# A change to a kernel

A Trainium2 kernel in Tile. Each change is traced through the code before it is run; then its result is given, and at the end why.

## The inputs

From the reference program:

~~~python
D_MODEL = 1024
BATCH = 1
SEQ = 256
DEPTH = 2
N_MIXERS = 2
N_POOL_LAYERS = (DEPTH + 1) // 2
N_MOBA_LAYERS = DEPTH // 2
POOL_WINDOWS = (2, 4, 8, 16)
N_POOL_GROUPS = len(POOL_WINDOWS)
POOL_GROUP = D_MODEL // N_POOL_GROUPS
HEAD_DIM = 64
N_HEADS = D_MODEL // HEAD_DIM
MOBA_BLOCK = 256
MOBA_TOPK = 3
Q_CHUNK = 128
NUM_BUCKETS = 32
MAX_DISTANCE = 1024
D_FF = 4 * D_MODEL
EPS = 1e-6
kernel_name = "hybrid_pool_moba_adaln_block"
_drawn_inputs = setup_inputs
def setup_inputs(seed: int = 0) -> dict:
    key = jax.random.key(seed)
    ks = jax.random.split(key, 16)
    f32 = jnp.float32
    D = D_MODEL
    nrm = lambda k, shape, s: jax.random.normal(k, shape, f32) * s
    return {
        "x": nrm(ks[0], (BATCH, SEQ, D), 1.0),
        "c": nrm(ks[1], (BATCH, D), 1.0),
        "rel_bias": nrm(ks[2], (NUM_BUCKETS, N_HEADS), 0.5),
        "w_mod": nrm(ks[3], (DEPTH, D, 6 * D), 0.5 * D ** -0.5),
        "b_mod": nrm(ks[4], (DEPTH, 6 * D), 0.02),
        "norm_mix": 1.0 + nrm(ks[5], (DEPTH, D), 0.02),
        "norm_mlp": 1.0 + nrm(ks[6], (DEPTH, D), 0.02),
        "w_pool": nrm(ks[7], (N_POOL_LAYERS, N_POOL_GROUPS, POOL_GROUP, POOL_GROUP), POOL_GROUP ** -0.5),
        "pool_scale": 1.0 + nrm(ks[8], (N_POOL_LAYERS, D), 0.05),
        "w_qkv": nrm(ks[9], (N_MOBA_LAYERS, D, 3 * D), D ** -0.5),
        "w_o": nrm(ks[10], (N_MOBA_LAYERS, D, D), D ** -0.5),
        "w_up": nrm(ks[11], (DEPTH, D, D_FF), D ** -0.5),
        "w_down": nrm(ks[12], (DEPTH, D_FF, D), D_FF ** -0.5),
        "norm_final": 1.0 + nrm(ks[13], (D,), 0.02),
    }
def setup_inputs(seed=0):
    import zlib
    import numpy as np
    out = dict(_drawn_inputs(seed))
    spreads = {}
    factors = {'norm_mix': 8.0,
     'norm_mlp': 4.482,
     'pool_scale': 4.186,
     'norm_final': 7.333,
     'rel_bias': 5.39}
    for name, (base, spread) in spreads.items():
        noise = np.random.default_rng([zlib.crc32(name.encode()), seed]).standard_normal(out[name].shape)
        drawn = base * np.exp(spread * noise) if base else spread * noise
        out[name] = __import__('jax').numpy.asarray(drawn.astype(out[name].dtype))
    for name, factor in factors.items():
        out[name] = (out[name] * factor).astype(out[name].dtype)
    return out
~~~

## The kernel

This version passes the check below. Parts that the changes do not touch are left out, as marked.

~~~python
from collections import deque
from contextlib import ExitStack
import concourse.bass as bass
import concourse.tile as tile
from concourse import mybir
from concourse._compat import with_exitstack
F32 = mybir.dt.float32
F32R = mybir.dt.float32r
AF = mybir.ActivationFunctionType
ALU = mybir.AluOpType
AX = mybir.AxisListType
PSUM = bass.MemoryType.PSUM
P = 128
S = 256
D = 1024
KD = D // P
FF = 4 * D
KF = FF // P
H = 16
DH = 64
NP = H // 2
WINDOWS = (2, 4, 8, 16)
PAD = 8
EPS = 1e-6
NBUCKET = 32
REV = P - 1 + S
MASKED = -1e30
TPC = 16
HALF = TPC // 2
LO = S + 2
V_BMOD = 0
V_NMIX = V_BMOD + 2 * 6 * KD
V_NMLP = V_NMIX + 2 * KD
V_PSC = V_NMLP + 2 * KD
V_NF = V_PSC + KD
V_C = V_NF + KD
V_RC = V_C + KD
V_ID = V_RC + 4 * 16
V_PICK = V_ID + P
V_ALL = V_PICK + 32
GROUPS = (3, 2, 1, 0)
PAIRS = {f"sh{j}": ((0, 1, j), (0, 0, j)) for j in range(4)}
# ... lines 43 to 45 left out
BY_VECTOR = {"g10", "shift1", "shift2"}
G_UP0, G_UP1, G_QKV, G_WO = 14, 4, 4, 5
def k_major_first(ns, kt, g):
    return [(n, k) for k in range(kt) for n in ns[:g]] + [(n, k) for n in ns[g:] for k in range(kt)]
UP_ORDER = [k_major_first(list(range(KF)), KD, g) for g in (G_UP0, G_UP1)]
DN_ORDER = k_major_first(list(range(KD)), KF, 0)
QKV_SEQ = [(0, 0), (0, 1)]
for _p in range(1, NP):
    QKV_SEQ += [(_p, 0), (_p, 1), (_p - 1, 2)]
QKV_SEQ += [(NP - 1, 2)]
QKV_ORDER = k_major_first([3 * p + j for p, j in QKV_SEQ], KD, G_QKV)
WO_ORDER = k_major_first(list(range(KD)), KD, G_WO)
UP_STEPS = KF * KD // HALF
DN_STEPS = UP_STEPS
QKV_STEPS = 3 * NP * KD // HALF
WO_STEPS = KD * KD // HALF
STEP_DN0 = UP_STEPS
STEP_QKV = STEP_DN0 + DN_STEPS
STEP_WO = STEP_QKV + QKV_STEPS
STEP_UP1 = STEP_WO + WO_STEPS
STEP_DN1 = STEP_UP1 + UP_STEPS
N_STEPS = STEP_DN1 + DN_STEPS
def spread(first, last, n):
    return [first + (last - first) * i // n for i in range(n)]
LATE_MODS = [(0, 5, 0), (1, 1, 0), (0, 5, 1), (1, 1, 1), (0, 5, 2), (1, 1, 2), (0, 5, 3), (1, 1, 3)]
LATE_MODS += [(1, m, j) for m in (0, 2, 4, 3, 5) for j in range(4)]
LATE_STEPS = (
    spread(17, STEP_DN0, 4)
    + spread(STEP_DN0, STEP_QKV - 2, 12)
    + spread(STEP_QKV + 7, STEP_WO - 1, 8)
    + spread(STEP_DN1 - 4, STEP_DN1 + 18, 4)
)
AHEAD = 3
PAIR_GAP = 8
N2_AT, N3_AT = 16, 18
RAW_BUFS = 5
N_NORMED, NORMED_AT, NORMED_GAP = 16, 30, 11
HEAD_STEPS = 12
def load_order():
    order = []
    def pair(name):
        order.extend(("c", name, i) for i in range(2))
    for j in GROUPS:
        pair(f"sh{j}")
        order.append(("p", j))
    pair("g32")
    pair("g10")
    pair("mlp0")
    order.extend([("w0a",), ("w0b",), ("w", 1)])
    order.extend([("m", 0, 4, 1), ("c", "shift1", 0), ("w", 2), ("w", 3), ("m", 0, 4, 2), ("c", "shift2", 0)])
    order.extend([("w", 4), ("m", 0, 4, 3), ("m", 0, 3, 3), ("w", 5)])
    late = 0
    for h in range(HEAD_STEPS - AHEAD, N_STEPS):
        while late < len(LATE_STEPS) and LATE_STEPS[late] <= h:
            order.append(("m",) + LATE_MODS[late])
            late += 1
        if (h + AHEAD) % 2 == 0 and h + AHEAD < N_STEPS:
            order.append(("w", (h + AHEAD) // 2))
    return order
LOADS = load_order()
# ... lines 106 to 118 left out
):
    nc = tc.nc
    const = ctx.enter_context(tc.tile_pool(name="const", bufs=1))
    raw_p = ctx.enter_context(tc.tile_pool(name="raw", bufs=RAW_BUFS))
    split_p = ctx.enter_context(tc.tile_pool(name="split", bufs=AHEAD + 1))
    xp = ctx.enter_context(tc.tile_pool(name="xp", bufs=1))
    act = ctx.enter_context(tc.tile_pool(name="act", bufs=1))
    tmp = ctx.enter_context(tc.tile_pool(name="tmp", bufs=2))
    dram = ctx.enter_context(tc.tile_pool(name="dram", bufs=1, space=bass.MemoryType.DRAM))
    ps = ctx.enter_context(tc.tile_pool(name="ps", bufs=8, space=PSUM))
    ctx.enter_context(tc.manual_schedule())
    def bank(name):
        return ps.tile([P, 512], F32, tag="ps", name=name)
    def al_tile(shape, name, dt=F32):
        return act.tile(shape, dt, tag="al", bufs=KF, name=name)
    def hl_tile(name):
        return act.tile([P, 2 * S + 4], F32R, tag="hl", bufs=KD, name=name)
    loaded = {}
    n_issued = [0]
    def raw_tile(name):
        return raw_p.tile([P, TPC * P], F32, tag="raw", name="raw_" + name)
    def issue():
        i = n_issued[0]
        if i == len(LOADS):
            return
        n_issued[0] += 1
        key = LOADS[i]
        half = HALF * P
        if key[0] == "p":
            t = al_tile([P, 4 * P], f"wp{key[1]}")
            nc.sync.dma_start(t, w_pool[0][:, key[1] * 4 * P : (key[1] + 1) * 4 * P])
        elif key[0] == "w0a":
            t = loaded["w", 0] = raw_tile("w_0")
            nc.sync.dma_start(t[:, :half], w_all[0][:, :half])
        elif key[0] == "w0b":
            t = loaded["w", 0]
            nc.sync.dma_start(t[:, half:], w_all[0][:, half:])
        else:
            if key[0] == "c":
                layer, m, j = PAIRS[key[1]][key[2]]
                src = w_mod[layer, m * 4 + j]
            else:
                src = w_mod[key[1], key[2] * 4 + key[3]] if key[0] == "m" else w_all[key[1]]
            t = raw_tile("_".join(str(a) for a in key))
            nc.sync.dma_start(t, src)
        loaded[key] = t
        if n_issued[0] < len(LOADS) and LOADS[n_issued[0]][0] in ("p", "w0b"):
            issue()
    vec = const.tile([P, V_ALL], F32, name="vec")
    nc.sync.dma_start(vec, small)
    x = xp.tile([P, KD, S], F32, name="x")
    xs = [x[:, k] for k in range(KD)]
    nc.scalar.dma_start(x, xT.rearrange("p (a b) -> p a b", a=KD))
    for _ in range(RAW_BUFS):
        issue()
    ident = vec[:, V_ID : V_ID + P]
    pick = vec[:, V_PICK : V_PICK + 32]
    rc = vec[:, V_RC : V_RC + 64].rearrange("p (a b) -> p a b", a=4)
    ones = const.tile([P, 1], F32, name="ones")
    nc.vector.memset(ones, 1.0)
    epsc = const.tile([P, 1], F32, name="epsc")
    nc.vector.memset(epsc, EPS)
    warm = const.tile([P, 1], F32, name="warm")
    nc.scalar.activation(warm, ones, AF.Silu)
    ccol = const.tile([P, KD], F32, name="ccol")
    nc.scalar.activation(ccol, vec[:, V_C : V_C + KD], AF.Silu)
    nc.scalar.activation(warm, ones, AF.Sqrt)
    cact = const.tile([P, D], F32, name="cact")
    rb = const.tile([NBUCKET, H], F32, name="rb")
    nc.gpsimd.dma_start(rb, rel_bias)
    oh = const.tile([NBUCKET, S], F32, name="oh")
    nc.gpsimd.dma_start(oh, onehot)
    brow = const.tile([H, REV], F32, name="brow")
    nc.gpsimd.memset(brow[:, : P - 1], MASKED)
    ready = deque()
    def split_hi(h, between=None):
        raw = loaded["w", h // 2][:, h % 2 * HALF * P : (h % 2 + 1) * HALF * P]
        hi = split_p.tile([P, HALF * P], F32R, tag="whi", name=f"w{h}_hi")
        if between is None:
            nc.scalar.copy(hi, raw)
        else:
            a = HALF // 2 * P
            nc.scalar.copy(hi[:, :a], raw[:, :a])
            between()
            nc.scalar.copy(hi[:, a:], raw[:, a:])
        return raw, hi
    def split_lo(h, raw, hi):
        lo = split_p.tile([P, HALF * P], F32R, tag="wlo", name=f"w{h}_lo")
        nc.vector.tensor_sub(lo, raw, hi.bitcast(F32))
        if h % 2 == 1:
            issue()
        ready.extend((hi[:, t * P : (t + 1) * P], lo[:, t * P : (t + 1) * P]) for t in range(HALF))
    def split(h):
        if h < N_STEPS:
            split_lo(h, *split_hi(h))
    def mm_wide(b, w, hl, start, stop):
        hi, lo = w
        nc.tensor.matmul(b, hi, hl[:, : 2 * S], start=start, stop=False)
        nc.tensor.matmul(b[:, S:], lo, hl[:, :S], start=False, stop=stop)
    def mm_sum(dst, w, xh, xl, start, stop):
        hi, lo = w
        nc.tensor.matmul(dst, hi, xh, start=start, stop=False)
        nc.tensor.matmul(dst[:, :S], hi, xl, start=False, stop=False)
        nc.tensor.matmul(dst, lo, xh, start=False, stop=stop)
    def mm_sums(todo):
        for i in range(3):
            for dst, w, xh, xl, start, stop in todo:
                nc.tensor.matmul(
                    dst, w[i // 2], xl if i == 1 else xh, start=start and i == 0, stop=stop and i == 2
                )
    mods = {(i, m): const.tile([P, KD], F32, name=f"mod{i}_{m}") for i in range(2) for m in range(6)}
    known = set()
    def mod_bias(layer, m, j):
        b0 = V_BMOD + (layer * 6 + m) * KD + 2 * j
        return vec[:, b0 : b0 + 2]
    def mod_dve(key, a):
        layer, m, j = key
        raw = loaded[("m",) + key].rearrange("p (a b) -> p a b", a=2)
        dst = mods[layer, m][:, 2 * j : 2 * j + 2]
        nc.vector.scalar_tensor_tensor(
            raw[:, a], raw[:, a], 1.0, cact, op0=ALU.mult, op1=ALU.mult, accum_out=dst[:, a : a + 1]
        )
        if a == 1:
            nc.vector.tensor_add(dst, dst, mod_bias(*key))
            known.add(key)
            issue()
    def pair_mm(name, i, region):
# ... lines 246 to 248 left out
        cols = slice(0, 64) if whole else slice(0, P)
# ... lines 250 to 257 left out
    def pair_out(name, i, region, tiles=(0, 1)):
        key = PAIRS[name][i]
        layer, m, j = key
        base = 0 if name in BY_VECTOR else 64 * i
        for a in tiles:
            t = tmp.tile([P, 32], F32, tag="pk", bufs=4, name="pk")
            nc.vector.scalar_tensor_tensor(
                t, region[:, base + a * 32 : base + (a + 1) * 32], mod_bias(*key)[:, a : a + 1], pick,
                op0=ALU.add, op1=ALU.mult, accum_out=mods[layer, m][:, 2 * j + a : 2 * j + a + 1],
            )
        known.add(key)
    def mod(*key):
        for a in range(2):
            mod_dve(key, a)
            yield
    junk = [bank("junk")]
    fill = act.tile([P, 2, S], F32, tag="T", bufs=NP, name="fill")[:, 0]
    nc.vector.memset(fill, 1.0)
    def keep_warm(n):
        for _ in range(n):
            nc.tensor.matmul(junk[0][:, :S], fill[:, :P], fill, start=True, stop=True)
    def weave(*streams):
        streams = list(streams)
        while streams:
            for g in list(streams):
                try:
                    next(g)
                except StopIteration:
                    streams.remove(g)
    def gain(layer, m, v0, g, j0=0, j1=KD):
        assert all((layer, m, j) in known for j in range(j0 // 2, j1 // 2))
        v = v0 + layer * KD
        nc.vector.scalar_tensor_tensor(
            g[:, j0:j1], mods[layer, m][:, j0:j1], 1.0, vec[:, v + j0 : v + j1], op0=ALU.add, op1=ALU.mult
        )
    def modv(layer, m, k=None):
        assert all((layer, m, j) in known for j in (range(4) if k is None else (k // 2,))), (layer, m)
        return mods[layer, m]
    class Rms:
        def __init__(self, name):
            self.name = name
            self.bank = None
            self.sq = {}
            self.acc = None
        def square(self, k):
            if k == 0:
                t = self.acc = xp.tile([P, S], F32, tag="ssq", bufs=1, name=f"{self.name}_acc")
            else:
                t = self.sq[k] = tmp.tile([P, S], F32, tag="sq", bufs=3, name=f"{self.name}_sq{k}")
            nc.scalar.activation(t, xs[k], AF.Square)
        def fold(self, k):
            if k > 0:
                nc.vector.tensor_add(self.acc, self.acc, self.sq.pop(k))
        def sums(self, sq, stop):
            first = self.bank is None
            if first:
                self.bank = bank(f"{self.name}_rms")
            for t in range(2):
                nc.tensor.matmul(
                    self.bank[:, t : t + 1], sq[:, t * P : (t + 1) * P], ones, start=first and t == 0, stop=stop,
                    skip_group_check=True,
                )
        def total(self):
            return self.bank[:, :2]
        def rstd(self):
            n = self.name
            total = self.total()
            s = tmp.tile([P, 2], F32, tag="s", name=f"{n}_s")
            nc.scalar.activation(s, total, AF.Sqrt, scale=1.0 / D, bias=epsc)
            v = tmp.tile([P, 2], F32, tag="v", name=f"{n}_v")
            nc.vector.tensor_scalar(v, total, -0.5 / D, -0.5 * EPS, op0=ALU.mult, op1=ALU.add)
            y = tmp.tile([P, 2], F32, tag="y", name=f"{n}_y")
            nc.vector.reciprocal(y, s)
            q = tmp.tile([P, 2], F32, tag="q", name=f"{n}_q")
            nc.vector.tensor_mul(q, y, y)
            nc.vector.tensor_mul(q, q, v)
            self.r = tmp.tile([P, 2], F32, tag="r", name=f"{n}_r")
            nc.vector.scalar_tensor_tensor(self.r, q, 1.5, y, op0=ALU.add, op1=ALU.mult)
        def spread(self):
            for t in range(2):
                nc.tensor.matmul(
                    self.bank[:, S + t * P : S + (t + 1) * P], self.r[:, t : t + 1].to_broadcast([P, P]), ident,
                    start=True, stop=True,
                )
            return self.bank[:, S : 2 * S]
        def to_sbuf(self):
            R = tmp.tile([P, S], F32, tag="R", name=f"{self.name}_R")
            nc.scalar.copy(R, self.bank[:, S : 2 * S])
            return R
    class WideRms(Rms):
        def sums(self, sq, stop):
            first = self.bank is None
            if first:
                self.bank = bank(f"{self.name}_rms")
            nc.tensor.matmul(self.bank[:, :S], fill[:, :P], sq, start=first, stop=stop)
        def total(self):
            own = tmp.tile([P, 2], F32, tag="own", name=f"{self.name}_own")
            for t in range(2):
                d = tmp.tile([P, S], F32, tag="sq", bufs=3, name=f"{self.name}_d{t}")
                nc.vector.scalar_tensor_tensor(
                    d[:, :P], self.bank[:, t * P : (t + 1) * P], 1.0, ident, op0=ALU.mult, op1=ALU.mult,
                    accum_out=own[:, t : t + 1],
                )
            return own
    def scaled(k, R, name):
        t = al_tile([P, S], f"{name}_xr{k}")
        nc.vector.tensor_mul(t, xs[k], R)
        return t
    def unnormed(name, k, gs):
        t = hl_tile(f"{name}_raw{k}")
        nc.scalar.activation(t[:, :S], xs[k], AF.Copy, scale=gs[:, k : k + 1])
        nc.vector.scalar_tensor_tensor(
            t[:, LO : LO + S], xs[k], gs[:, k : k + 1], t[:, :S].bitcast(F32), op0=ALU.mult, op1=ALU.subtract
        )
        return t
    def shift_columns(t, k, sh):
        nc.scalar.copy(t[:, S : S + 1], sh[:, k : k + 1])
        nc.vector.tensor_sub(t[:, S + 1 : LO], sh[:, k : k + 1], t[:, S : S + 1].bitcast(F32))
    def unnormed_out(b, R, name):
        u = tmp.tile([P, S], F32, tag="u", bufs=5, name=f"{name}_u")
        nc.vector.tensor_mul(u, b[:, :S], R)
        e = tmp.tile([P, 1], F32, tag="b", bufs=4, name=f"{name}_b")
        nc.vector.tensor_reduce(e, b[:, S:LO], axis=AX.X, op=ALU.add)
        return u, e
    def residual(b, k, gate):
        t = tmp.tile([P, S], F32, tag="rt", name="rt")
        nc.scalar.activation(t, b[:, S:], AF.Copy, scale=gate[:, k : k + 1])
        nc.vector.tensor_add(t, t, xs[k])
        nc.vector.scalar_tensor_tensor(xs[k], b[:, :S], gate[:, k : k + 1], t, op0=ALU.mult, op1=ALU.add)
    def residual_sum(src, k, gate):
        nc.vector.scalar_tensor_tensor(xs[k], src, gate[:, k : k + 1], xs[k], op0=ALU.mult, op1=ALU.add)
    rms = Rms("n0")
    sq = [al_tile([P, 2, S], f"n0_sq{i}") for i in range(4)]
    keep_warm(13)
    for i in range(4):
        nc.scalar.activation(sq[i], x[:, 2 * i : 2 * i + 2], AF.Square)
    pms = [bank("pma"), bank("pmb")]
    region = {}
    for i, name in enumerate(["sh3", "sh2", "sh1", "sh0", "g32", ("g10", 0), ("g10", 1), "mlp0"]):
        region[name] = pms[i % 2][:, i // 2 * P : (i // 2 + 1) * P]
    nc.vector.tensor_add(sq[0], sq[0], sq[1])
# ... lines 399 to 403 left out
    gs = const.tile([P, KD], F32, name="gs0_1")
    def pad_tile(name, clear):
        t = al_tile([P, 2, PAD + S], name)
        if clear:
            nc.gpsimd.memset(t[:, :, :PAD], 0.0)
        return t
    pads = [pad_tile(f"ph{g}", True) for g in range(4)]
    pd = [None] * 4
    def mixer(g):
        w = WINDOWS[g]
        gain(0, 1, V_NMIX, gs, 2 * g, 2 * g + 2)
        sh = mods[0, 0]
        h = pads[g]
        for a in range(2):
            k = 2 * g + a
            nc.scalar.activation(
                h[:, a, PAD:], xr[g][:, a], AF.Identity, bias=sh[:, k : k + 1], scale=gs[:, k : k + 1]
            )
        yield
# ... lines 423 to 432 left out
        e = tmp.tile([P, 2, 16], F32, tag="pe", name=f"pe{g}")
# ... lines 434 to 438 left out
    def pool_products(g):
        b = pools[g] = bank(f"pool{g}")
        wp = loaded["p", g].rearrange("p (t n) -> p t n", t=4)
        for n in range(2):
            for k in range(2):
                nc.tensor.matmul(
                    b[:, n * S : (n + 1) * S], wp[:, 2 * n + k], pd[g][:, k], start=k == 0, stop=k == 1
                )
    g1 = const.tile([P, KD], F32, name="g1p")
    n1 = WideRms("n1")
    sq1 = {}
    def pool_out(g):
        cols = slice(2 * g, 2 * g + 2)
        nc.vector.tensor_mul(g1[:, cols], mods[0, 2][:, cols], vec[:, V_PSC + 2 * g : V_PSC + 2 * g + 2])
        for n in (1, 0):
            residual_sum(pools[g][:, n * S : (n + 1) * S], 2 * g + n, g1)
            sq1[2 * g + n] = al_tile([P, S], f"n1_sq{2 * g + n}")
            nc.scalar.activation(sq1[2 * g + n], xs[2 * g + n], AF.Square)
    def pool_sum(k):
        n1.sums(sq1[k], k == 0)
    def take(name, half):
        pair_mm(name, half, region.get((name, half)) or region[name])
    def given(name, i, tiles=(0, 1)):
        pair_out(name, i, region.get((name, i)) or region[name], tiles)
    def both_given(name):
        for i in range(2):
            given(name, i)
# ... lines 466 to 468 left out
    R = rms.spread().rearrange("p (a b) -> p a b", a=1).to_broadcast([P, 2, S])
# ... lines 470 to 475 left out
    xr = [None] * 4
    def normed(g):
        xr[g] = al_tile([P, 2, S], f"n0_xr{g}")
        nc.vector.tensor_mul(xr[g], x[:, 2 * g : 2 * g + 2], R)
# ... lines 480 to 490 left out
    for _ in range(4):
# ... lines 492 to 534 left out
    gs01 = const.tile([P, KD], F32, name="gs0_4")
    junk[0] = bank("junk2")
    keep_warm(2)
    hl = [None] * KD
    class Input:
        def __init__(self, j):
            self.ks = (2 * j, 2 * j + 1)
            self.u = {}
        def gain(self):
            gain(0, 4, V_NMLP, gs01, self.ks[0], self.ks[1] + 1)
        def scaled(self, R, a=None):
            for k in self.ks if a is None else self.ks[a : a + 1]:
                self.u[k] = tmp.tile([P, S], F32, tag="h", bufs=2, name=f"h01_u{k}")
                nc.vector.scalar_tensor_tensor(self.u[k], xs[k], gs01[:, k : k + 1], R, op0=ALU.mult, op1=ALU.mult)
        def high(self, a=None):
            sh = modv(0, 3, self.ks[0])
            for k in self.ks if a is None else self.ks[a : a + 1]:
                hl[k] = hl_tile(f"h01_{k}")
                nc.scalar.activation(hl[k][:, :S], self.u[k], AF.Identity, bias=sh[:, k : k + 1])
        def low(self, k):
            nc.vector.scalar_tensor_tensor(
                hl[k][:, S : 2 * S], self.u[k], modv(0, 3, k)[:, k : k + 1], hl[k][:, :S].bitcast(F32),
                op0=ALU.add, op1=ALU.subtract,
            )
        def all(self, R):
            self.gain()
            self.scaled(R)
            self.high()
            for k in self.ks:
                self.low(k)
    now = [0]
    due = {}
    late = [0]
    def later(d, fn):
        due.setdefault(now[0] + d, []).append(fn)
    def late_mods(h):
        while late[0] < 2 * len(LATE_STEPS) and LATE_STEPS[late[0] // 2] + late[0] % 2 <= h:
            mod_dve(LATE_MODS[late[0] // 2], late[0] % 2)
            late[0] += 1
    def next_tile():
        t = now[0]
        todo = due.pop(t, [])
        while todo:
            for fn in todo:
                fn()
            todo = due.pop(t, [])
        if t % HALF == 0:
            h = t // HALF
            if h >= HEAD_STEPS - AHEAD:
                late_mods(h)
                if STEP_UP1 <= h < STEP_DN1 - AHEAD:
                    w = split_hi(h + AHEAD)
                    later(HALF // 2, lambda: split_lo(h + AHEAD, *w))
                else:
                    split(h + AHEAD)
        now[0] += 1
        return ready.popleft()
    def up(layer, hl, R, normed=None):
        name = f"m{layer}u"
        g = (G_UP0, G_UP1)[layer]
        al = [None] * KF
        banks = {}
        first_tiles = []
        def done(n):
            nm = f"{name}{n}"
            def join():
                b = None
                if R is None:
                    u = tmp.tile([P, S], F32, tag="u", bufs=5, name=f"{nm}_u")
                    nc.scalar.activation(u, banks[n][:, :S], AF.Relu)
                else:
                    u, b = unnormed_out(banks[n], R[0], nm)
                later(1 if R is None else 2, lambda: square(u, b))
            def join_wide():
                u = tmp.tile([P, S], F32, tag="u", bufs=5, name=f"{nm}_u")
                nc.scalar.activation(u, banks[n][:, S:], AF.Copy)
                def square_wide():
                    nc.vector.tensor_add(u, banks[n][:, :S], u)
                    nc.vector.scalar_tensor_tensor(u, u, 0.0, u, op0=ALU.max, op1=ALU.mult)
                    later(2, lambda: high(n, u))
                later(2, square_wide)
            def square(u, b):
                if R is not None:
                    nc.scalar.activation(u, u, AF.Relu, bias=b)
                nc.scalar.activation(u, u, AF.Square)
                high(n, u)
            def join_pair():
                u = act.tile([P, 2, S], F32, tag="T", bufs=NP, name=f"{nm}_u")
                nc.scalar.activation(u, banks[n].rearrange("p (a b) -> p a b", a=2), AF.Relu)
                later(1, lambda: square_pair(u))
            def square_pair(u):
                nc.vector.tensor_mul(u, u, u)
                later(3, lambda: high(n - 1, u[:, 0]))
                later(7, lambda: high(n, u[:, 1]))
            def high(n, u):
                t = al_tile([P, 2 * S], f"{name}{n}_al", F32R)
                nc.scalar.copy(t[:, :S], u)
                later(HALF - 1, lambda: low(n, u, t))
            def low(n, u, t):
                nc.vector.tensor_sub(t[:, S:], u, t[:, :S].bitcast(F32))
                al[n] = t
            if R is not None and n >= N_NORMED:
                later(0, join_wide)
            elif n >= g:
                later(0, join)
            elif R is not None:
                later(HALF * n, join)
            elif n % 2 == 1:
                later(PAIR_GAP * (n // 2), join_pair)
# ... lines 644 to 665 left out
        return al
    def matmul_out(banks, n, k, w, t, last_k, wide):
        if wide and n < KD - 1:
            mm_wide(banks[n], w, t, k == 0, k == last_k)
        else:
            mm_sum(banks[n][:, :S], w, t[:, :S], t[:, S:], k == 0, k == last_k)
    def tile_out(banks, n, gate, rms, after, wide, wait=0):
        if n < KD - 1:
            def res():
                if wide:
                    residual(banks[n], n, gate())
                else:
                    residual_sum(banks[n][:, :S], n, gate())
                later(2, lambda: (rms.square(n), after(n)))
                later(4, lambda: rms.fold(n))
# ... lines 681 to 685 left out
    def down(layer, al, rms, after):
        name = f"m{layer}d"
        banks = {}
        for n, k in DN_ORDER:
            w = next_tile()
            if k == 0:
                banks[n] = bank(f"{name}{n}")
            matmul_out(banks, n, k, w, al[k], KF - 1, True)
            if k == KF - 1:
                tile_out(banks, n, lambda n=n: modv(layer, 5, n), rms, after, True)
    def norm_tail(rms, R, at):
        later(at, lambda: (rms.sums(rms.acc, False), rms.sums(rms.sq.pop(KD - 1), True)))
        later(at + 1, rms.rstd)
        def keep():
            rms.spread()
            R[0] = rms.to_sbuf()
        later(at + 10, keep)
    def head(d, *fns):
        def run():
            for fn in fns:
                fn()
        later(d, run)
    def mods_of(m, j):
        return lambda: weave(mod(0, m, j))
    def splits(*hs):
        return lambda: [split(h) for h in hs]
    def take_late(name, half):
        def run():
            if name not in region:
                region[name] = bank("pmc")[:, :P]
            take(name, half)
        return run
    def inputs(j):
        return lambda: Input(j).all(R1)
    def inputs_with_shift(j):
        def run():
            x = Input(j)
            x.gain()
            x.scaled(R1)
            given(f"shift{j}", 0)
            x.high()
            for k in x.ks:
                x.low(k)
        return run
# ... lines 730 to 755 left out
    T = []
    def bias_row():
        pb = bank("pb")
        nc.tensor.matmul(pb[:H, :S], rb, oh, start=True, stop=True)
        nc.vector.tensor_copy(brow[:, P - 1 :], pb[:H, :S])
        bd = dram.tile([H, REV], F32, name="bd")
        nc.gpsimd.dma_start(bd, brow)
        def window(p):
            t = act.tile([P, 2, S], F32, tag="T", bufs=NP, name=f"T{p}")
            nc.sync.dma_start(
                t, bass.AP(tensor=bd.tensor, offset=bd.offset + 2 * p * REV, ap=[[1, P], [REV, 2], [1, S]])
            )
            T.append(t)
        for p in range(NP):
            later(8 + 12 * p, lambda p=p: window(p))
    later(225, bias_row)
    al = up(0, hl, None)
    raws = [None] * KD
    gs10 = const.tile([P, KD], F32, name="gs1_1")
    def before_qkv(n):
        if n % 2 == 0:
            gain(1, 1, V_NMIX, gs10, n, n + 2)
        raws[n] = unnormed("h10", n, gs10)
        for k in range(n if n > KD - 3 else 0 if n == KD - 3 else KD, n + 1):
            shift_columns(raws[k], k, modv(1, 0))
    rms = Rms("n2")
    down(0, al, rms, before_qkv)
    R = [None]
    norm_tail(rms, R, N2_AT)
    class Pair:
        def __init__(self, p):
            self.p = p
            self.qk = None
            self.mx, self.sm, self.rs, self.PT, self.v = {}, {}, {}, {}, None
        def dst(self, j):
            p = self.p
            if self.qk is None:
                self.qk = al_tile([P, 2, S], f"qk{p}")
            if j == 2:
                self.vT = tmp.tile([P, S], F32, tag="vT", name=f"vT{p}")
                return self.vT[:, ::-1]
            return self.qk[:, 0] if j == 0 else self.qk[:, 1, ::-1]
        def done(self, j, b):
            u, e = unnormed_out(b, R[0], f"qkv{self.p}_{j}")
            later(1, lambda: nc.scalar.activation(self.dst(j), u, AF.Identity, bias=e))
            if j == 1:
                later(10, self.scores)
            if j == 2:
                later(9, self.values)
        def scores(self):
            p = self.p
            self.sc = [bank(f"sc{p}_{e}") for e in range(2)]
            for t in range(2):
                n = (t + 1) * P
                for e in range(2):
                    rows = slice(e * DH, (e + 1) * DH)
                    nc.tensor.matmul(
                        self.sc[e][:, t * P : t * P + n], self.qk[rows, 0, t * P : (t + 1) * P],
                        self.qk[rows, 1, S - n :], start=True, stop=True,
                    )
            self.prob = [al_tile([P, 2, (t + 1) * P], f"L{p}_{t}") for t in range(2)]
            for i, (t, e) in enumerate(((0, 0), (0, 1), (1, 0), (1, 1))):
                later(2 + i, lambda t=t, e=e: self.logits(t, e))
                later(10 + i, lambda t=t, e=e: self.exp(t, e))
                later(16 + i, lambda t=t, e=e: self.normalize(t, e))
            later(25, lambda: self.transposes(0))
            later(26, lambda: self.transposes(1))
        def logits(self, t, e):
            n = (t + 1) * P
            L = self.prob[t]
            nc.vector.scalar_tensor_tensor(
                L[:, e], self.sc[e][:, t * P : t * P + n], DH**-0.5, T[self.p][:, e, :n], op0=ALU.mult, op1=ALU.add
            )
            if e == 1:
                self.mx[t] = tmp.tile([P, 2], F32, tag="mx", bufs=4, name=f"mx{self.p}_{t}")
                nc.vector.tensor_reduce(self.mx[t], L, axis=AX.X, op=ALU.max, negate=True)
        def exp(self, t, e):
            L = self.prob[t]
            if e == 0:
                self.sm[t] = tmp.tile([P, 2], F32, tag="sm", bufs=4, name=f"sm{self.p}_{t}")
            nc.scalar.activation(
                L[:, e], L[:, e], AF.Exp, bias=self.mx[t][:, e : e + 1], accum_out=self.sm[t][:, e : e + 1]
            )
            if e == 1:
                self.rs[t] = tmp.tile([P, 2], F32, tag="rs", bufs=4, name=f"rs{self.p}_{t}")
                nc.vector.reciprocal(self.rs[t], self.sm[t])
            if self.p == NP - 1 and t + e == 2:
                nc.scalar.activation(warm, ones, AF.Sqrt)
        def normalize(self, t, e):
            L = self.prob[t][:, e]
            nc.scalar.activation(L, L, AF.Copy, scale=self.rs[t][:, e : e + 1])
        def transposes(self, e):
            p = self.p
            pt = bank(f"pt{p}_{e}")
            for i, src in enumerate((self.prob[0][:, e, :], self.prob[1][:, e, P:], self.prob[1][:, e, :P])):
                nc.tensor.transpose(pt[:, i * P : (i + 1) * P], src, ident)
            PT = al_tile([P, 3 * P], f"PT{p}_{e}")
            later(1, lambda: nc.scalar.copy(PT, pt[:, : 3 * P]))
            self.PT[e] = PT
            self.have()
        def values(self):
            p = self.p
            pv = bank(f"pv{p}")
            for t in range(2):
                nc.tensor.transpose(pv[:, t * P : (t + 1) * P], self.vT[:, t * P : (t + 1) * P], ident)
            self.v = tmp.tile([P, 2, P], F32, tag="v2", name=f"v{p}")
            later(1, lambda: nc.scalar.copy(self.v.rearrange("p a b -> p (a b)"), pv[:, :S]))
            self.have()
        def have(self):
            if self.v is not None and len(self.PT) == 2:
                later(9 if self.p < NP - 1 else 5, self.outputs)
        def outputs(self):
            p = self.p
            po = bank(f"po{p}")
            for e in range(2):
                cols = slice(e * DH, (e + 1) * DH)
                nc.tensor.matmul(po[cols, :S], self.v[:, 1, cols], self.PT[e][:, :S], start=True, stop=False)
                nc.tensor.matmul(po[cols, P:S], self.v[:, 0, cols], self.PT[e][:, S:], start=False, stop=True)
            def split_o():
                o = al_tile([P, 2 * S], f"ol{p}", F32R)
                nc.scalar.copy(o[:, :S], po[:, :S])
                def low():
                    nc.vector.tensor_sub(o[:, S:], po[:, :S], o[:, :S].bitcast(F32))
                    ol[p] = o
                later(1, low)
            later(2, split_o)
    ol = [None] * NP
    pairs = [Pair(p) for p in range(NP)]
    banks = {}
    for i, (n, k) in enumerate(QKV_ORDER):
        w = next_tile()
        p, j = divmod(n, 3)
        if k == 0:
            banks[n] = bank(f"qkv{p}_{j}")
        t = raws[k]
        mm_sum(banks[n][:, :LO], w, t[:, :LO], t[:, LO : LO + S], k == 0, k == KD - 1)
        if k == KD - 1:
            later(4 * (i % G_QKV) if i < G_QKV * KD else 0, lambda p=p, j=j, b=banks[n]: pairs[p].done(j, b))
    raws = [None] * KD
    gs11 = const.tile([P, KD], F32, name="gs1_4")
    def before_mlp1(n):
        if n == 0:
            gain(1, 4, V_NMLP, gs11)
        raws[n] = unnormed("h11", n, gs11)
        shift_columns(raws[n], n, modv(1, 3))
    rms = Rms("n3")
    banks = {}
    for n, k in WO_ORDER:
        w = next_tile()
        if k == 0:
            banks[n] = bank(f"wo{n}")
        matmul_out(banks, n, k, w, ol[k], KD - 1, False)
        if k == KD - 1:
            tile_out(banks, n, lambda: modv(1, 2), rms, before_mlp1, False, 3 * n if n < G_WO else 0)
    R = [None]
    norm_tail(rms, R, N3_AT)
    normed = [None] * KD
    def normed_tile(k):
        u = tmp.tile([P, S], F32, tag="h", bufs=2, name=f"h11_u{k}")
        t = act.tile([P, 2 * S], F32R, tag="T", bufs=NP, name=f"h11_{k}")
        sh = modv(1, 3, k)[:, k : k + 1]
        nc.vector.scalar_tensor_tensor(u, xs[k], gs11[:, k : k + 1], R[0], op0=ALU.mult, op1=ALU.mult)
        later(2, lambda: nc.scalar.activation(t[:, :S], u, AF.Identity, bias=sh))
        def low():
            nc.vector.scalar_tensor_tensor(
                t[:, S:], u, sh, t[:, :S].bitcast(F32), op0=ALU.add, op1=ALU.subtract
            )
            normed[k] = t
        later(6, low)
    for k in range(KD):
        later(NORMED_AT + NORMED_GAP * k, lambda k=k: normed_tile(k))
    al = up(1, raws, R, normed)
    rms = Rms("nf")
    zs = [act.tile([P, 2, S], F32, tag="T", bufs=NP, name=f"z{i}") for i in range(KD // 2)]
    def gained(k):
        nc.scalar.activation(
            zs[k // 2][:, k % 2], xs[k], AF.Copy, scale=vec[:, V_NF + k : V_NF + k + 1]
        )
    down(1, al, rms, lambda n: gained(n) if n < KD - 1 else None)
    zT = [[bank(f"zT{t}_{i}") for i in range(2)] for t in range(2)]
    def turned(k):
        for t in range(2):
            a = k % 4 * P
            nc.tensor.transpose(zT[t][k // 4][:, a : a + P], zs[k // 2][:, k % 2, t * P : (t + 1) * P], ident)
    rms.sums(rms.acc, False)
    for k in range(KD // 2):
        turned(k)
    rms.sums(rms.sq.pop(KD - 1), True)
    gained(KD - 1)
    for k in range(KD // 2, KD):
# ... lines 946 to 949 left out
    def scaled_out(t, a, b):
        for i in range(2):
            lo, hi = max(a, i * D // 2), min(b, (i + 1) * D // 2)
            if lo < hi:
                src = zT[t][i][:, lo - i * D // 2 : hi - i * D // 2]
                if t == 0:
                    nc.vector.tensor_scalar_mul(y[t][:, lo:hi], src, r[t])
                else:
                    nc.scalar.activation(y[t][:, lo:hi], src, AF.Copy, scale=r[t])
        nc.sync.dma_start(out[t * P : (t + 1) * P, a:b], y[t][:, a:b])
    scaled_out(0, 0, S)
# ... lines 961 to 963 left out
def kernel(x, c, rel_bias, w_mod, b_mod, norm_mix, norm_mlp, w_pool, pool_scale,
# ... lines 965 to 968 left out
    asf = lambda a: np.ascontiguousarray(np.asarray(a))
    def cols(v):
        v = asf(v).reshape(-1, P)
        return v.T
    def chunks(t):
        n = t.shape[0] // TPC
        return asf(t.reshape(n, TPC, P, P).transpose(0, 2, 1, 3).reshape(n, P, TPC * P))
    def tiles(w):
        kt, nt = w.shape[0] // P, w.shape[1] // P
        return w.reshape(kt, P, nt, P).transpose(2, 0, 1, 3)
# ... lines 979 to 992 left out
    def ordered(w, order):
        t = tiles(w)
        return chunks(np.stack([t[n, k] for n, k in order]))
# ... lines 996 to 1007 left out
    small = np.concatenate(
        [cols(b_mod), cols(norm_mix), cols(norm_mlp), cols(pool_scale), cols(norm_final), cols(c),
         rcount.reshape(P, 64), np.eye(P, dtype=np.float32),
         np.tile(np.eye(32, dtype=np.float32), (4, 1))],
# ... lines 1012 to 1024 left out
    args = [
        nc.dram_tensor(f"in_{n}", a.shape, mybir.dt.from_np(a.dtype), kind="ExternalInput").ap()
        for n, a in arrays.items()
    ]
    o = nc.dram_tensor("out_0", (S, D), F32, kind="ExternalOutput").ap()
# ... lines 1030 to 1035 left out
~~~

## The check

Each version is built for the chip and then run in the instruction-level simulator with its race detector on. The run must end, and the outputs must be finite and agree with the reference within bounds. A version can fail by a data race, a semaphore race, a deadlock, NaN or inf, wrong values, a read of memory that it has not written, or a refusal by the build. The simulator fills memory that was never written with NaN and refuses most reads of bytes that still belong to an earlier tile. Tile gives a tile its slot at its first write; tiles of one tag take their slots in the order in which the code first writes them, while other ready work may be reordered; a deadlock over slots is found when the kernel is built. The race detector takes semaphore waits and drains, with what follows from them, as order. Queue order serves between TensorE's matmuls and transposes, except in the row-tile case below; on another engine it does not order a compute instruction's write after an earlier compute instruction's read, whatever the distance. It also counts as data races, when nothing orders them, two engines on one PSUM bank and 32-partition quadrant, reads included; two matmuls from different row tiles of one tiling mode into one bank and quadrant; and two Pool instructions in which different Q7 cores both read or both write the same 16 partitions, the cores being counted from each operand's start partition. A wait on an engine's compute instruction covers its earlier compute instructions. Most reads of SBUF or PSUM bytes last written under another tensor's name are refused, padding included.

## Change 1, to the kernel above

~~~diff
--- before.py
+++ after.py
@@ -49,11 +49,11 @@
     return [(n, k) for k in range(kt) for n in ns[:g]] + [(n, k) for n in ns[g:] for k in range(kt)]
 UP_ORDER = [k_major_first(list(range(KF)), KD, g) for g in (G_UP0, G_UP1)]
 DN_ORDER = k_major_first(list(range(KD)), KF, 0)
-QKV_SEQ = [(0, 0), (0, 1)]
-for _p in range(1, NP):
-    QKV_SEQ += [(_p, 0), (_p, 1), (_p - 1, 2)]
-QKV_SEQ += [(NP - 1, 2)]
-QKV_ORDER = k_major_first([3 * p + j for p, j in QKV_SEQ], KD, G_QKV)
+QKV_ORDER = []
+for _h in range(2):
+    _qk = [3 * p + j for p in range(4 * _h, 4 * _h + 4) for j in range(2)]
+    QKV_ORDER += k_major_first(_qk, KD, 0 if _h else G_QKV)
+    QKV_ORDER += [(3 * p + 2, k) for k in range(KD) for p in range(4 * _h, 4 * _h + 4)]
 WO_ORDER = k_major_first(list(range(KD)), KD, G_WO)
 UP_STEPS = KF * KD // HALF
 DN_STEPS = UP_STEPS
@@ -68,11 +68,13 @@
 def spread(first, last, n):
     return [first + (last - first) * i // n for i in range(n)]
 LATE_MODS = [(0, 5, 0), (1, 1, 0), (0, 5, 1), (1, 1, 1), (0, 5, 2), (1, 1, 2), (0, 5, 3), (1, 1, 3)]
-LATE_MODS += [(1, m, j) for m in (0, 2, 4, 3, 5) for j in range(4)]
+LATE_MODS += [(1, m, j) for m in (0, 2) for j in range(4)]
+LATE_MODS += [(1, m, j) for j in range(4) for m in (4, 3)]
+LATE_MODS += [(1, 5, j) for j in range(4)]
 LATE_STEPS = (
     spread(17, STEP_DN0, 4)
-    + spread(STEP_DN0, STEP_QKV - 2, 12)
-    + spread(STEP_QKV + 7, STEP_WO - 1, 8)
+    + spread(STEP_DN0, STEP_QKV - 2, 13)
+    + spread(STEP_QKV + 8, STEP_WO + 6, 7)
     + spread(STEP_DN1 - 4, STEP_DN1 + 18, 4)
 )
 AHEAD = 3
@@ -80,6 +82,9 @@
 N2_AT, N3_AT = 16, 18
 RAW_BUFS = 5
 N_NORMED, NORMED_AT, NORMED_GAP = 16, 30, 11
+QKV_NORMED_AT, QKV_NORMED_GAP = 29, 6
+SCORES_AT = (46, 65, 84, 103, 122, 138, 155, 172)
+OUTPUTS_AT = (101, 108, 118, 137, 198, 203, 208, 213)
 HEAD_STEPS = 12
 def load_order():
     order = []
@@ -207,7 +212,7 @@
         nc.vector.tensor_sub(lo, raw, hi.bitcast(F32))
         if h % 2 == 1:
             issue()
-        ready.extend((hi[:, t * P : (t + 1) * P], lo[:, t * P : (t + 1) * P]) for t in range(HALF))
+        ready.extend((hi, lo, t * P) for t in range(HALF))
     def split(h):
         if h < N_STEPS:
             split_lo(h, *split_hi(h))
@@ -386,6 +391,16 @@
         nc.vector.scalar_tensor_tensor(xs[k], b[:, :S], gate[:, k : k + 1], t, op0=ALU.mult, op1=ALU.add)
     def residual_sum(src, k, gate):
         nc.vector.scalar_tensor_tensor(xs[k], src, gate[:, k : k + 1], xs[k], op0=ALU.mult, op1=ALU.add)
+    def normed_tile(k, gs, sh, R, t, into, engine):
+        u = tmp.tile([P, S], F32, tag="h", bufs=2, name=f"n1_u{k}")
+        engine.scalar_tensor_tensor(u, xs[k], gs[:, k : k + 1], R[0], op0=ALU.mult, op1=ALU.mult)
+        later(2, lambda: nc.scalar.activation(t[:, :S], u, AF.Identity, bias=sh))
+        def low():
+            nc.vector.scalar_tensor_tensor(
+                t[:, S:], u, sh, t[:, :S].bitcast(F32), op0=ALU.add, op1=ALU.subtract
+            )
+            into[k] = t
+        later(6, low)
     rms = Rms("n0")
     sq = [al_tile([P, 2, S], f"n0_sq{i}") for i in range(4)]
     keep_warm(13)
@@ -571,7 +586,7 @@
         while late[0] < 2 * len(LATE_STEPS) and LATE_STEPS[late[0] // 2] + late[0] % 2 <= h:
             mod_dve(LATE_MODS[late[0] // 2], late[0] % 2)
             late[0] += 1
-    def next_tile():
+    def next_columns():
         t = now[0]
         todo = due.pop(t, [])
         while todo:
@@ -589,6 +604,12 @@
                     split(h + AHEAD)
         now[0] += 1
         return ready.popleft()
+    def next_tile():
+        hi, lo, a = next_columns()
+        return hi[:, a : a + P], lo[:, a : a + P]
+    def next_block():
+        hi, lo, a = [next_columns() for _ in range(4)][0]
+        return hi[:, a : a + 4 * P], lo[:, a : a + 4 * P]
     def up(layer, hl, R, normed=None):
         name = f"m{layer}u"
         g = (G_UP0, G_UP1)[layer]
@@ -782,26 +803,34 @@
     down(0, al, rms, before_qkv)
     R = [None]
     norm_tail(rms, R, N2_AT)
+    qkv0 = now[0]
+    def at(t, fn):
+        assert t >= now[0] - qkv0, (t, now[0] - qkv0)
+        later(t - (now[0] - qkv0), fn)
+    normed = [None] * KD
+    def qkv_normed(k):
+        t = al_tile([P, 2 * S], f"h10_{k}", F32R)
+        normed_tile(k, gs10, modv(1, 0, k)[:, k : k + 1], R, t, normed, nc.vector)
+    for k in range(KD):
+        at(QKV_NORMED_AT + QKV_NORMED_GAP * k, lambda k=k: qkv_normed(k))
     class Pair:
         def __init__(self, p):
             self.p = p
             self.qk = None
-            self.mx, self.sm, self.rs, self.PT, self.v = {}, {}, {}, {}, None
-        def dst(self, j):
-            p = self.p
-            if self.qk is None:
-                self.qk = al_tile([P, 2, S], f"qk{p}")
-            if j == 2:
-                self.vT = tmp.tile([P, S], F32, tag="vT", name=f"vT{p}")
-                return self.vT[:, ::-1]
-            return self.qk[:, 0] if j == 0 else self.qk[:, 1, ::-1]
+            self.mx, self.sm, self.rs, self.PT = {}, {}, {}, {}
+            at(SCORES_AT[p], self.scores)
+            at(OUTPUTS_AT[p], self.outputs)
         def done(self, j, b):
-            u, e = unnormed_out(b, R[0], f"qkv{self.p}_{j}")
-            later(1, lambda: nc.scalar.activation(self.dst(j), u, AF.Identity, bias=e))
-            if j == 1:
-                later(10, self.scores)
-            if j == 2:
-                later(9, self.values)
+            if j == 0:
+                self.qk = al_tile([P, 2, S], f"qk{self.p}")
+            dst = self.qk[:, j]
+            if self.p < NP // 2:
+                u, e = unnormed_out(b, R[0], f"qkv{self.p}_{j}")
+                later(1, lambda: nc.scalar.activation(dst, u, AF.Identity, bias=e))
+            else:
+                u = tmp.tile([P, S], F32, tag="u", bufs=5, name=f"qkv{self.p}_{j}_u")
+                nc.scalar.activation(u, b[:, S:], AF.Copy)
+                later(2, lambda: nc.vector.tensor_add(dst, b[:, :S], u))
         def scores(self):
             p = self.p
             self.sc = [bank(f"sc{p}_{e}") for e in range(2)]
@@ -811,7 +840,7 @@
                     rows = slice(e * DH, (e + 1) * DH)
                     nc.tensor.matmul(
                         self.sc[e][:, t * P : t * P + n], self.qk[rows, 0, t * P : (t + 1) * P],
-                        self.qk[rows, 1, S - n :], start=True, stop=True,
+                        self.qk[rows, 1, :n], start=True, stop=True,
                     )
             self.prob = [al_tile([P, 2, (t + 1) * P], f"L{p}_{t}") for t in range(2)]
             for i, (t, e) in enumerate(((0, 0), (0, 1), (1, 0), (1, 1))):
@@ -824,7 +853,8 @@
             n = (t + 1) * P
             L = self.prob[t]
             nc.vector.scalar_tensor_tensor(
-                L[:, e], self.sc[e][:, t * P : t * P + n], DH**-0.5, T[self.p][:, e, :n], op0=ALU.mult, op1=ALU.add
+                L[:, e], self.sc[e][:, t * P : t * P + n], DH**-0.5, T[self.p][:, e, :n][:, ::-1],
+                op0=ALU.mult, op1=ALU.add,
             )
             if e == 1:
                 self.mx[t] = tmp.tile([P, 2], F32, tag="mx", bufs=4, name=f"mx{self.p}_{t}")
@@ -847,30 +877,20 @@
         def transposes(self, e):
             p = self.p
             pt = bank(f"pt{p}_{e}")
-            for i, src in enumerate((self.prob[0][:, e, :], self.prob[1][:, e, P:], self.prob[1][:, e, :P])):
+            for i, src in enumerate((self.prob[0][:, e, :], self.prob[1][:, e, :P], self.prob[1][:, e, P:])):
                 nc.tensor.transpose(pt[:, i * P : (i + 1) * P], src, ident)
             PT = al_tile([P, 3 * P], f"PT{p}_{e}")
             later(1, lambda: nc.scalar.copy(PT, pt[:, : 3 * P]))
             self.PT[e] = PT
-            self.have()
-        def values(self):
-            p = self.p
-            pv = bank(f"pv{p}")
-            for t in range(2):
-                nc.tensor.transpose(pv[:, t * P : (t + 1) * P], self.vT[:, t * P : (t + 1) * P], ident)
-            self.v = tmp.tile([P, 2, P], F32, tag="v2", name=f"v{p}")
-            later(1, lambda: nc.scalar.copy(self.v.rearrange("p a b -> p (a b)"), pv[:, :S]))
-            self.have()
-        def have(self):
-            if self.v is not None and len(self.PT) == 2:
-                later(9 if self.p < NP - 1 else 5, self.outputs)
         def outputs(self):
             p = self.p
             po = bank(f"po{p}")
+            v = values[p // 4]
             for e in range(2):
-                cols = slice(e * DH, (e + 1) * DH)
-                nc.tensor.matmul(po[cols, :S], self.v[:, 1, cols], self.PT[e][:, :S], start=True, stop=False)
-                nc.tensor.matmul(po[cols, P:S], self.v[:, 0, cols], self.PT[e][:, S:], start=False, stop=True)
+                a = p % 4 * P + e * DH
+                out = slice(e * DH, (e + 1) * DH)
+                nc.tensor.matmul(po[out, :S], v[0][:, a : a + DH], self.PT[e][:, :S], start=True, stop=False)
+                nc.tensor.matmul(po[out, P:S], v[1][:, a : a + DH], self.PT[e][:, S:], start=False, stop=True)
             def split_o():
                 o = al_tile([P, 2 * S], f"ol{p}", F32R)
                 nc.scalar.copy(o[:, :S], po[:, :S])
@@ -879,25 +899,46 @@
                     ol[p] = o
                 later(1, low)
             later(2, split_o)
+    values = [None] * 2
+    def values_of(h):
+        b = [bank(f"v{h}_{t}") for t in range(2)]
+        for k in range(KD):
+            hi, lo = next_block()
+            for t in range(2):
+                own = slice(t * P, (t + 1) * P)
+                xh, xl = normed[k][:, :S][:, own], normed[k][:, S:][:, own]
+                nc.tensor.matmul(b[t], xh, hi, start=k == 0, stop=False)
+                nc.tensor.matmul(b[t], xh, lo, start=False, stop=False)
+                nc.tensor.matmul(b[t], xl, hi, start=False, stop=k == KD - 1)
+        v = values[h] = [al_tile([P, 4 * P], f"v{h}_{t}_sb") for t in range(2)]
+        def out(t):
+            nc.scalar.copy(v[t], b[t])
+        for t in range(2):
+            later(t, lambda t=t: out(t))
     ol = [None] * NP
     pairs = [Pair(p) for p in range(NP)]
-    banks = {}
-    for i, (n, k) in enumerate(QKV_ORDER):
-        w = next_tile()
-        p, j = divmod(n, 3)
-        if k == 0:
-            banks[n] = bank(f"qkv{p}_{j}")
-        t = raws[k]
-        mm_sum(banks[n][:, :LO], w, t[:, :LO], t[:, LO : LO + S], k == 0, k == KD - 1)
-        if k == KD - 1:
-            later(4 * (i % G_QKV) if i < G_QKV * KD else 0, lambda p=p, j=j, b=banks[n]: pairs[p].done(j, b))
+    for h in range(2):
+        banks = {}
+        for i, (n, k) in enumerate(QKV_ORDER[h * 12 * KD : h * 12 * KD + KD * KD]):
+            w = next_tile()
+            p, j = divmod(n, 3)
+            if k == 0:
+                banks[n] = bank(f"qkv{p}_{j}")
+            if h == 0:
+                t = raws[k]
+                mm_sum(banks[n][:, :LO], w, t[:, :LO], t[:, LO : LO + S], k == 0, k == KD - 1)
+            else:
+                mm_wide(banks[n], w, normed[k], k == 0, k == KD - 1)
+            if k == KD - 1:
+                later(4 * (i % G_QKV) if h == 0 and i < G_QKV * KD else 0, lambda p=p, j=j, b=banks[n]: pairs[p].done(j, b))
+        values_of(h)
     raws = [None] * KD
     gs11 = const.tile([P, KD], F32, name="gs1_4")
     def before_mlp1(n):
-        if n == 0:
-            gain(1, 4, V_NMLP, gs11)
+        if n % 2 == 0:
+            gain(1, 4, V_NMLP, gs11, n, n + 2)
         raws[n] = unnormed("h11", n, gs11)
-        shift_columns(raws[n], n, modv(1, 3))
+        shift_columns(raws[n], n, modv(1, 3, n))
     rms = Rms("n3")
     banks = {}
     for n, k in WO_ORDER:
@@ -910,20 +951,11 @@
     R = [None]
     norm_tail(rms, R, N3_AT)
     normed = [None] * KD
-    def normed_tile(k):
-        u = tmp.tile([P, S], F32, tag="h", bufs=2, name=f"h11_u{k}")
+    def normed_at(k):
         t = act.tile([P, 2 * S], F32R, tag="T", bufs=NP, name=f"h11_{k}")
-        sh = modv(1, 3, k)[:, k : k + 1]
-        nc.vector.scalar_tensor_tensor(u, xs[k], gs11[:, k : k + 1], R[0], op0=ALU.mult, op1=ALU.mult)
-        later(2, lambda: nc.scalar.activation(t[:, :S], u, AF.Identity, bias=sh))
-        def low():
-            nc.vector.scalar_tensor_tensor(
-                t[:, S:], u, sh, t[:, :S].bitcast(F32), op0=ALU.add, op1=ALU.subtract
-            )
-            normed[k] = t
-        later(6, low)
+        normed_tile(k, gs11, modv(1, 3, k)[:, k : k + 1], R, t, normed, nc.vector)
     for k in range(KD):
-        later(NORMED_AT + NORMED_GAP * k, lambda k=k: normed_tile(k))
+        later(NORMED_AT + NORMED_GAP * k, lambda k=k: normed_at(k))
     al = up(1, raws, R, normed)
     rms = Rms("nf")
     zs = [act.tile([P, 2, S], F32, tag="T", bufs=NP, name=f"z{i}") for i in range(KD // 2)]
~~~

### Trace

1. The hunks, in order.
   - `QKV_ORDER`: two halves, each with 64 q/k tiles and then 32 v tiles. The v tiles are k-major over four pairs.
   - `LATE_MODS` and `LATE_STEPS`: reordered, with spreads of 13 and 7 in place of 12 and 8.
   - New constants `QKV_NORMED_AT`, `SCORES_AT`, `OUTPUTS_AT`.
   - `ready` now holds `(hi, lo, t * P)`. `next_columns`, `next_tile` and `next_block` consume it.
   - `normed_tile` is hoisted (tag `h`, 2 slots). `qkv_normed` adds eight `al` tiles.
   - `Pair`: keys are no longer reversed, the bias is read with `[::-1]`, and `vT`, `pv` and `v2` are gone. `outputs` reads `values[p // 4]`.
   - `values_of`: two banks and two `al` tiles per half.
   - The main loop runs in halves, the second with `mm_wide`. `before_mlp1` gains by twos.

2. Tile order. `k_major_first` over 8 entries gives 64 tiles, the v list gives 32, and the total is 192 = 24 steps of 8. The slice `[h * 12 * KD : h * 12 * KD + KD * KD]` is 0..63 and 96..159, exactly the q/k tiles. `values_of` consumes 8 blocks of 4, so columns 64..95 and 160..191. Blocks are 4-aligned and steps hold 8 tiles, so a block never crosses a `hi` tile. `ordered` and `chunks` place consecutive tiles side by side, so `hi[:, a : a + 4 * P]` is the weight rows of k against the v columns of four pairs. The line that calls `ordered` for w_qkv is left out; the printed helper takes the order as an argument.

3. Do the split slots survive `next_block`? It calls `next_columns` four times before its matmuls are emitted. At t = 64 the call runs `split(h + 3)`, which takes the slot of step h-1. The last matmul of h-1 was emitted for t = 63. At t = 72 the previous block (68..71) is likewise already emitted. Four slots suffice.

4. Mod schedule. The steps are 17,20,24,28; then 32,34,36,38,41,43,45,48,50,52,55,57,59; then 72,75,78,81,84,87,90; then 124,129,135,140. That is 28 against 8+8+8+4 = 28 mods. Each becomes known one step later.
   - (1,0,3) is known at 49; the columns for n = 5 are wanted after step 56.
   - (1,2,3) is known at 58, and WO starts at 88.
   - For `before_mlp1`, (1,4,0) comes at 60 and (1,3,0) at 73. The first WO output ends at column 228, step 92.
   - (1,3,3), the last, is known at 91, before any WO output. The asserts hold.

5. Raw loads. `load_order` uses the same step list, and `issue()` follows each finished weight chunk or mod. Mods lie at least two steps apart, so consumption order equals load order, with five outstanding. No key is missing and no slot cycle forms.

6. `normed` readiness, columns counted from `qkv0`. `norm_tail` sets `R[0]` at 16+10 = 26, and the first `qkv_normed` is at 29. `normed[k]` is set at 29+6k+6: 35 for k=0, 53 for k=3, 77 for k=7. Block k is used after column 67+4k: 67, 79, 95. The second half starts at 96. `xs[k]` does not change until the WO residuals. Tag `h`: u(k+1) is written at 35+6k just before `low(k)`, two live. u(k+2) comes at 41+6k, after the release.

7. q/k readiness. In the first half, `done` falls due at 29, 34, 39, 44, then 40, 48, 56, 64, each with an activation one later. Scores run at 46, 65, 84, 103, and pair 3 needs 65. In the second half, `done` for (4,1),(5,1),(6,1),(7,1) is at 112, 128, 144, 160 and the add two later. Scores run at 122, 138, 155, 172. j = 0 precedes j = 1 each time, so `self.qk` exists.

8. Values and outputs. `v0` copies are at 96 and 97, `v1` copies at 192 and 193. PT copies come at scores+26 and +27: 73, 92, 111, 130, 149, 165, 182, 199. Outputs are at 101, 108, 118, 137, 198, 203, 208, 213, all later. `ol[p]` is set three columns after: 104, 111, 121, 140, 201, 206, 211, 216. WO reads `ol[k]` first at 192+5k: 212 for k=4, 217, 222, 227 for k=7. None is still `None`.

9. Does the attention arithmetic still match? Before, column j of a tile of n keys held key n-1-j beside bias `T[..., j]`. Now column c holds key c, and `T[self.p][:, e, :n][:, ::-1]` gives element n-1-c, the same bias. PT blocks are key 0/query 0, key 0/query 1, key 1/query 1. `v[0]` multiplies the first two, and `v[1]` the third into `P:S`. `values_of` uses tokens as stationary columns, so tokens land on partitions as the contraction needs, and `a = p % 4 * P + e * DH` picks the head. The product keeps xh·hi, xh·lo and xl·hi.

10. Second-half q/k. `mm_wide` puts hi·xh in `:S`, and hi·xl plus lo·xh in `S:`. `done` copies `S:` and adds `:S`. R and shift are already in `normed`, so leaving both out of `done` is right. The add has one PSUM input, within the Trainium skill's PSUM page limit for VectorE.

11. Accumulation bits. Each `b[t]` fills a whole bank and only k = 0 carries `start`. In `po`, e = 0 writes quadrants 0-1 and e = 1 quadrants 2-3. By the skill's PSUM page `first_mm` clears only the bank in the quadrants written, so neither group spoils the other. The values matmuls contract over all 128 rows, and the two score heads (rows 0-63, 64-127) go to separate banks.

12. PSUM slots, the tightest count.
    - Around 104: `po0`, two `sc3`, `qkv4_0`, `qkv4_1`, five banks.
    - At 64..97 the two v banks stand beside two `sc` or `pt` banks and a finishing q/k bank.
    - At 198: wo0..wo4, `pt7_0` from 197, then `po4`, then `pt7_1`. The `pt7_0` copy runs last in that column's list. That makes exactly 8; `v1` banks were last read at 193 and `sc7` at 177.
    - `po5` at 203 follows the last read of `po4` at 201.

    Would a rotating assignment jam here? In the passing order, wo0 stays open while sc7, pv7, pt7 and po7 are taken, more than eight tiles in a row, and its product needs pair 7. Slots must therefore come from whatever is free, and 8 of 8 fits.

13. `al` slots (32). MLP0's tiles are last read before column 0. Near 190 there are 8 h10, 6 PT, 2 prob and 4 ol, with 2 v added at 192: about 22. Near 130 it is no more. `hl` raws are free after 63. T windows end by 177, before the h11 tiles. `mx`, `sm` and `rs` have four slots, two per pair, with pairs at least 16 apart. A `[P, 4 * P]` tile is 2048 B under the pad tile's 2112 B, so the tag does not grow, and `vT` and `v2` leave.

14. Operands. `xh` and `xl` come from an F32R tile written whole, `:S` by ScalarE and `S:` by VectorE. `hi` and `lo` are F32R with 512 moving columns, the limit in the skill's TensorE page. The reversed bias is a free-dimension step of -1 inside its row. `prob` and `PT` are written in full before they are read, and Tile orders each cross-engine access.

15. Weighing. No fault was found. The riskiest new access is `pt7_1`'s first write at column 198, the eighth bank. It is closed by `v1`'s copies through `later(t, lambda t=t: out(t))` at 192 and 193. What remains is left-out host and tail code. The forecast is a pass.

Verdict before the run: it passes the check (chance of passing: 86 in 100).

### Result

The version read memory that it had not written, or went out of bounds.

~~~text
RuntimeError: Attempt to read data for sbuf tensor gs1_4_3973 (id: 639) accessed memory that's uninitialized
~~~

## Trying a fix

The message names `gs1_4`, the tile `gs11`. The change gains it by pairs, only on even n, so columns 4 and 5 wait for `before_mlp1(4)`. But WO outputs do not finish in order. Counted from WO's start, n=4 ends at column 39 and waits 3*4, so its residual likely falls due at 52. n=5 ends at column 47 with wait 0, due at 48. `after` follows two columns later: `before_mlp1(5)` at 50, `before_mlp1(4)` at 54. `unnormed` for n=5 thus reads `gs11[:, 5:6]` unwritten. The old code gained all eight columns at n=0. A repair can gain a pair at whichever member comes first. Returning to n=0 would need mods not all required yet. `before_qkv` keeps its parity test: `DN_ORDER` finishes in order, with no wait.

~~~diff
--- before.py
+++ after.py
@@ -935,7 +935,10 @@
     raws = [None] * KD
     gs11 = const.tile([P, KD], F32, name="gs1_4")
+    mlp1_gains = set()
     def before_mlp1(n):
-        if n % 2 == 0:
-            gain(1, 4, V_NMLP, gs11, n, n + 2)
+        j = n // 2
+        if j not in mlp1_gains:
+            mlp1_gains.add(j)
+            gain(1, 4, V_NMLP, gs11, 2 * j, 2 * j + 2)
         raws[n] = unnormed("h11", n, gs11)
         shift_columns(raws[n], n, modv(1, 3, n))
~~~

Pair 2 is now gained at n=5, before its first read, and n=4 finds it written. The mods (1, 4, 2) and (1, 3, 2) are known by steps 82 and 85, while n=5 ends in step 93, so the asserts hold. No tile, slot or bank is added, and the build already got through. What could remain is a fault in the MLP that the stopped run never reached, or wrong values from left-out host lines. A pass is likely. Chance of passing: 88 in 100.

The patched version passed the check.

The run confirms that filling each `gs11` pair at its first hook removes the uninitialized read, and that no second fault was hidden behind it in this check; the patched version was not run on a chip. The patch cures the fault and gives up nothing of the change. That the wait delays the residual was a guess at left-out lines, marked likely. The pass bears out the inversion itself: the patched hook acts differently from the failing one only where an odd n comes before its even partner. That the pair is n = 5 before n = 4 rests on the guess. "mods not all required yet" is loose: all (1, 4, j) mods are known by step 88, before the first WO output ends, so a fill of all eight columns at n = 0 would also have met its asserts.

## Why change 1 failed

This read, of bytes that nothing has written, is refused, by the check's own rule. Tile orders conflicting accesses as the code emits them, and cannot move a later fill in front of an earlier read of the same bytes. Before the change, `if n == 0` filled all eight columns at WO column 38, ahead of every other hook. On a chip (not run) `raws[5]` would be scaled by leftover SBUF bytes: real harm.

The trace in hindsight. Step 4 stopped short. It opened `before_mlp1`, checked when the mods become known, and ended "The asserts hold". That shows only that a gain can be computed when called. No step asked who writes column 5 of `gs11` before n = 5 reads it. `tile_out(..., 3 * n if n < G_WO else 0)` with `G_WO` = 5 was printed, and setting 36 + 4n for n below 5 against 48 for n = 5 shows the inversion, if the wait is taken as a delay.

The same step says the first output "ends at column 228"; its last tile is column 227, and 228 is when its `res` falls due.

Step 14 asserted written-before-read for `prob` and `PT` but left out the per-pair gain, and step 15 named a PSUM slot as the riskiest access. The patched version changed only the gain and passed.

To carry over. When a change splits a one-time fill into pieces written by per-output hooks, list the due time of every hook, with staggered waits included, and check that the write of each piece is emitted before every read of it, whether in the same hook or in an earlier one.
